# Layer loops of all five engines written out in Python, and the order of the vector engine's work inside the attention units

A Trainium2 kernel in raw Bass, reviewed for correctness before it was run.

## The reference

~~~python
import math
import jax, jax.numpy as jnp
from jax import lax
import numpy as np
D_MODEL = 1024
BATCH = 1
SEQ = 1024
DEPTH = 2
GRID_W = 64
Q_BLOCK = 128
HEAD_DIM = 64
N_HEADS_A = 8
N_KV_A = 2
N_HEADS_B = 4
MLA_Q_RANK = 192
MLA_KV_RANK = 128
MLA_NOPE = 64
MLA_ROPE = 32
MLA_V = 64
N_HEADS_C = 4
DIFF_QK = 32
DIFF_V = 64
D_FF = 2816
CONV_W = 3
ROPE_BASE = 10000.0
EPS = 1e-6
A_WIDTH = N_HEADS_A * HEAD_DIM + 2 * N_KV_A * HEAD_DIM
B_WIDTH = MLA_Q_RANK + MLA_KV_RANK + MLA_ROPE
C_WIDTH = 2 * N_HEADS_C * 2 * DIFF_QK + N_HEADS_C * DIFF_V
IN_WIDTH = A_WIDTH + B_WIDTH + C_WIDTH
MIX_WIDTH = N_HEADS_A * HEAD_DIM + N_HEADS_B * MLA_V + N_HEADS_C * DIFF_V
kernel_name = 'hybrid_parallel_heads_encoder'
def rmsnorm(x, g):
    xf = x.astype(jnp.float32)
    y = xf * lax.rsqrt(jnp.mean(xf * xf, axis=-1, keepdims=True) + EPS)
    return (y * g.astype(jnp.float32)).astype(x.dtype)
def softmax_f32(logits, scale, dtype):
    return jax.nn.softmax(logits.astype(jnp.float32) * scale, axis=-1).astype(dtype)
def axial_rope_tables(rows, cols, dim):
    nf = dim // 4
    inv = ROPE_BASE ** (-jnp.arange(nf, dtype=jnp.float32) / nf)
    ar = rows.astype(jnp.float32)[:, None] * inv
    ac = cols.astype(jnp.float32)[:, None] * inv
    return (jnp.cos(ar), jnp.sin(ar), jnp.cos(ac), jnp.sin(ac))
def _rotate(v, c, s):
    h = v.shape[-1] // 2
    v1, v2 = v[..., :h], v[..., h:]
    return jnp.concatenate([v1 * c - v2 * s, v2 * c + v1 * s], axis=-1)
def apply_axial_rope(x, tabs):
    S = x.shape[1]
    shp = (S,) + (1,) * (x.ndim - 3) + (-1,)
    cr, sr, cc, sc = [t.reshape(shp) for t in tabs]
    xf = x.astype(jnp.float32)
    half = x.shape[-1] // 2
    out = jnp.concatenate([_rotate(xf[..., :half], cr, sr), _rotate(xf[..., half:], cc, sc)], axis=-1)
    return out.astype(x.dtype)
def to_blocks(x):
    B, S = x.shape[:2]
    return jnp.moveaxis(x.reshape((B, S // Q_BLOCK, Q_BLOCK) + x.shape[2:]), 1, 0)
def from_blocks(o):
    nb, B, blk = o.shape[:3]
    return jnp.moveaxis(o, 0, 1).reshape((B, nb * blk) + o.shape[3:])
def gqa_axial_mixer(qa, ka, va, q_gain, k_gain, tabs):
    B, S, _ = qa.shape
    G = N_HEADS_A // N_KV_A
    q = apply_axial_rope(rmsnorm(qa.reshape(B, S, N_HEADS_A, HEAD_DIM), q_gain), tabs)
    k = apply_axial_rope(rmsnorm(ka.reshape(B, S, N_KV_A, HEAD_DIM), k_gain), tabs)
    v = va.reshape(B, S, N_KV_A, HEAD_DIM)
    scale = HEAD_DIM ** -0.5
    def block(qb):
        qg = qb.reshape(qb.shape[0], Q_BLOCK, N_KV_A, G, HEAD_DIM)
        logits = jnp.einsum('bqkgd,bskd->bkgqs', qg, k)
        p = softmax_f32(logits, scale, v.dtype)
        o = jnp.einsum('bkgqs,bskd->bqkgd', p, v)
        return o.reshape(qb.shape[0], Q_BLOCK, N_HEADS_A * HEAD_DIM)
    return from_blocks(lax.map(block, to_blocks(q)))
def mla_mixer(cq, ckv, kr, q_gain, w_uq, kv_gain, w_ukv, tabs):
    B, S, _ = cq.shape
    q = (rmsnorm(cq, q_gain) @ w_uq).reshape(B, S, N_HEADS_B, MLA_NOPE + MLA_ROPE)
    qn = q[..., :MLA_NOPE]
    qr = apply_axial_rope(q[..., MLA_NOPE:], tabs)
    kv = (rmsnorm(ckv, kv_gain) @ w_ukv).reshape(B, S, N_HEADS_B, MLA_NOPE + MLA_V)
    kn, v = kv[..., :MLA_NOPE], kv[..., MLA_NOPE:]
    kr = apply_axial_rope(kr, tabs)
    scale = (MLA_NOPE + MLA_ROPE) ** -0.5
    def block(args):
        qnb, qrb = args
        logits = jnp.einsum('bqhd,bshd->bhqs', qnb, kn) + jnp.einsum('bqhr,bsr->bhqs', qrb, kr)
        p = softmax_f32(logits, scale, v.dtype)
        return jnp.einsum('bhqs,bshe->bqhe', p, v)
    o = from_blocks(lax.map(block, (to_blocks(qn), to_blocks(qr))))
    return o.reshape(B, S, N_HEADS_B * MLA_V)
def diff_alibi_mixer(qc, kc, vc, lq1, lk1, lq2, lk2, subln, lam_init, pos):
    B, S, _ = qc.shape
    q = qc.reshape(B, S, N_HEADS_C, 2, DIFF_QK)
    k = kc.reshape(B, S, N_HEADS_C, 2, DIFF_QK)
    v = vc.reshape(B, S, N_HEADS_C, DIFF_V)
    f32 = jnp.float32
    lam = (jnp.exp(jnp.sum(lq1.astype(f32) * lk1.astype(f32)))
           - jnp.exp(jnp.sum(lq2.astype(f32) * lk2.astype(f32))) + lam_init)
    slopes = 2.0 ** (-8.0 * jnp.arange(1, N_HEADS_C + 1, dtype=f32) / N_HEADS_C)
    scale = DIFF_QK ** -0.5
    def block(args):
        qb, qp = args
        logits = jnp.einsum('bqhid,bshid->bhiqs', qb, k).astype(f32) * scale
        bias = -slopes[:, None, None, None] * jnp.abs(qp[:, None] - pos[None, :])[None, None]
        p = jax.nn.softmax(logits + bias, axis=-1)
        a = (p[:, :, 0] - lam * p[:, :, 1]).astype(v.dtype)
        return jnp.einsum('bhqs,bshe->bqhe', a, v)
    o = from_blocks(lax.map(block, (to_blocks(q), pos.reshape(S // Q_BLOCK, Q_BLOCK))))
    o = rmsnorm(o, subln) * (1.0 - lam_init)
    return o.reshape(B, S, N_HEADS_C * DIFF_V)
def conv_gated_mlp(h, w_up, conv_w, conv_b, w_down):
    u = h @ w_up
    up = jnp.pad(u, ((0, 0), (1, 1), (0, 0)))
    u = up[:, :-2] * conv_w[0] + up[:, 1:-1] * conv_w[1] + up[:, 2:] * conv_w[2] + conv_b
    g, val = u[..., :D_FF], u[..., D_FF:]
    return (jax.nn.silu(g) * val) @ w_down
def setup_inputs(seed: int = 0) -> dict:
    key = jax.random.key(seed)
    ks = jax.random.split(key, 21)
    def nrm(k, shape, scale):
        return scale * jax.random.normal(k, shape, jnp.float32)
    def gain(k, shape):
        return 1.0 + 0.02 * jax.random.normal(k, shape, jnp.float32)
    L = DEPTH
    return dict(
        x=jax.random.normal(ks[0], (BATCH, SEQ, D_MODEL), jnp.float32),
        norm_attn=gain(ks[1], (L, D_MODEL)),
        w_in=nrm(ks[2], (L, D_MODEL, IN_WIDTH), D_MODEL ** -0.5),
        q_norm_a=gain(ks[3], (L, HEAD_DIM)),
        k_norm_a=gain(ks[4], (L, HEAD_DIM)),
        q_a_norm_b=gain(ks[5], (L, MLA_Q_RANK)),
        w_uq_b=nrm(ks[6], (L, MLA_Q_RANK, N_HEADS_B * (MLA_NOPE + MLA_ROPE)), MLA_Q_RANK ** -0.5),
        kv_a_norm_b=gain(ks[7], (L, MLA_KV_RANK)),
        w_ukv_b=nrm(ks[8], (L, MLA_KV_RANK, N_HEADS_B * (MLA_NOPE + MLA_V)), MLA_KV_RANK ** -0.5),
        lambda_q1_c=nrm(ks[9], (L, DIFF_QK), 0.1),
        lambda_k1_c=nrm(ks[10], (L, DIFF_QK), 0.1),
        lambda_q2_c=nrm(ks[11], (L, DIFF_QK), 0.1),
        lambda_k2_c=nrm(ks[12], (L, DIFF_QK), 0.1),
        subln_c=gain(ks[13], (L, DIFF_V)),
        w_out=nrm(ks[14], (L, MIX_WIDTH, D_MODEL), MIX_WIDTH ** -0.5),
        norm_ffn=gain(ks[15], (L, D_MODEL)),
        w_up=nrm(ks[16], (L, D_MODEL, 2 * D_FF), D_MODEL ** -0.5),
        conv_w=nrm(ks[17], (L, CONV_W, 2 * D_FF), CONV_W ** -0.5),
        conv_b=nrm(ks[18], (L, 2 * D_FF), 0.01),
        w_down=nrm(ks[19], (L, D_FF, D_MODEL), D_FF ** -0.5),
        final_norm=gain(ks[20], (D_MODEL,)),
    )
def reference(x, norm_attn, w_in, q_norm_a, k_norm_a, q_a_norm_b, w_uq_b, kv_a_norm_b, w_ukv_b,
              lambda_q1_c, lambda_k1_c, lambda_q2_c, lambda_k2_c, subln_c, w_out,
              norm_ffn, w_up, conv_w, conv_b, w_down, final_norm):
    B, S, _ = x.shape
    ROWS = S // GRID_W
    rows = jnp.repeat(jnp.arange(ROWS, dtype=jnp.int32), GRID_W)
    cols = jnp.tile(jnp.arange(GRID_W, dtype=jnp.int32), ROWS)
    tabs_a = axial_rope_tables(rows, cols, HEAD_DIM)
    tabs_b = axial_rope_tables(rows, cols, MLA_ROPE)
    pos = jnp.arange(S, dtype=jnp.float32)
    sizes = [N_HEADS_A * HEAD_DIM, N_KV_A * HEAD_DIM, N_KV_A * HEAD_DIM,
             MLA_Q_RANK, MLA_KV_RANK, MLA_ROPE,
             N_HEADS_C * 2 * DIFF_QK, N_HEADS_C * 2 * DIFF_QK, N_HEADS_C * DIFF_V]
    splits = [int(c) for c in np.cumsum(sizes)[:-1]]
    for l in range(DEPTH):
        lam_init = 0.8 - 0.6 * math.exp(-0.3 * l)
        h = rmsnorm(x, norm_attn[l])
        z = h @ w_in[l]
        qa, ka, va, cq, ckv, kr, qc, kc, vc = jnp.split(z, splits, axis=-1)
        o_a = gqa_axial_mixer(qa, ka, va, q_norm_a[l], k_norm_a[l], tabs_a)
        o_b = mla_mixer(cq, ckv, kr, q_a_norm_b[l], w_uq_b[l], kv_a_norm_b[l], w_ukv_b[l], tabs_b)
        o_c = diff_alibi_mixer(qc, kc, vc, lambda_q1_c[l], lambda_k1_c[l], lambda_q2_c[l],
                               lambda_k2_c[l], subln_c[l], lam_init, pos)
        x = x + jnp.concatenate([o_a, o_b, o_c], axis=-1) @ w_out[l]
        h = rmsnorm(x, norm_ffn[l])
        x = x + conv_gated_mlp(h, w_up[l], conv_w[l], conv_b[l], w_down[l])
    return rmsnorm(x, final_norm)
_drawn_inputs = setup_inputs
def setup_inputs(seed=0):
    import zlib
    import numpy as np
    out = dict(_drawn_inputs(seed))
    spreads = {}
    factors = {'norm_attn': 2.745,
     'q_norm_a': 8.0,
     'k_norm_a': 8.0,
     'q_a_norm_b': 8.0,
     'kv_a_norm_b': 8.0,
     'lambda_q1_c': 4.842,
     'lambda_k1_c': 8.0,
     'subln_c': 5.061,
     'norm_ffn': 2.681,
     'conv_b': 5.476,
     'final_norm': 2.952}
    for name, (base, spread) in spreads.items():
        noise = np.random.default_rng([zlib.crc32(name.encode()), seed]).standard_normal(out[name].shape)
        drawn = base * np.exp(spread * noise) if base else spread * noise
        out[name] = __import__('jax').numpy.asarray(drawn.astype(out[name].dtype))
    for name, factor in factors.items():
        out[name] = (out[name] * factor).astype(out[name].dtype)
    return out
~~~

## The kernel before

This version passed the check below.

Parts that the change does not touch are left out, as marked.

~~~python
from contextlib import ExitStack
import numpy as np
import concourse.bass as bass
from concourse import mybir
F32 = mybir.dt.float32
F32R = mybir.dt.float32r
F16 = mybir.dt.float16
ALU = mybir.AluOpType
ACT = mybir.ActivationFunctionType
AX = mybir.AxisListType
P = 128
L, T, D = 2, 1024, 1024
KT = D // P
TT = T // P
HALF = 512
HD = 64
NA, NKV, NB, NC = 8, 2, 4, 4
QR, KVR, NOPE, ROPE = 192, 128, 64, 32
CQK = 32
FF = 2816
FT = FF // P
GROUPS = FT // 2
EPS = 1e-6
GRID_W = 64
A_Q, A_K, A_V = 0, 512, 640
B_CQ, B_CKV, B_KR = 768, 960, 1088
C_Q, C_K, C_V = 1120, 1376, 1632
TILES = [("cq0", B_CQ), ("cqr", B_CQ + P), ("ckv", B_CKV)]
TILES += [("cq_", C_Q), ("aq", A_Q), ("ck_", C_K), ("aq", A_Q + P), ("cq_", C_Q + P), ("aq", A_Q + 2 * P), ("ck_", C_K + P), ("aq", A_Q + 3 * P)]
TILES += [("ak", A_K), ("vc", C_V), ("vc", C_V + P), ("va", A_V)]
NT = len(TILES)
CQ1 = QR - P
KR0, KR1 = CQ1, CQ1 + ROPE
ITEMS = [0, 1, 2, "uq", "ukv"] + list(range(3, NT))
NI = len(ITEMS)
A_TILES = [t for t in range(NT) if TILES[t][0] in ("aq", "ak")]
C_TILES = [t for t in range(NT) if TILES[t][0] in ("cq_", "ck_")]
JOBS = {0: [("sx", 0)], 2: [("scq", 0)], 3: [("sckv", 0)], 4: [("uq", 0), ("uq", 1), ("uq", 2)], 5: [("sa", 4), ("ukv", 0), ("ukv", 1)],
        6: [("ukv", 2), ("ukv", 3)], 7: [("sa", 6)], 8: [("tr", 0), ("tr", 1)], 9: [("sa", 8)], 11: [("sa", 10)], 12: [("sa", 11)],
        13: [("tv", 12)], 14: [("tv", 13), ("tv", 14)]}
JOB_LIST = [j for t in range(NT) for j in JOBS.get(t, [])]
NJ = len(JOB_LIST)
AHEAD = {2: 3}
SQUARED = [0, 1, 2] + A_TILES
OUTS = [1] + A_TILES
EVENTS = {3: [("z", 3)], 4: [("uq", 1), ("uq", 2), ("kr", 1)], 5: [("uq", 0), ("z", 5), ("ukv", 0), ("ukv", 1), ("z", 4)],
          7: [("z", 7), ("z", 6)], 8: [("tr", 0), ("tr", 1)], 9: [("z", 9), ("z", 8)], 11: [("z", 10)], 12: [("z", 11)],
          13: [("tv", 12)], 14: [("tv", 13), ("tv", 14)]}
EVENT_LIST = [e_ for t in range(NT) for e_ in EVENTS.get(t, [])]
WHOLE = [("tv", 12), ("tv", 13)]
SPLITS = [e_ for e_ in EVENT_LIST if e_ not in WHOLE]
EARLY = EVENT_LIST.index(("z", 4)) + 1
SLOTS = 5
SLOT_OF = [n % SLOTS if n < EARLY else n % 2 for n in range(len(EVENT_LIST))]
V_NEXT, V_FFN, V_QG, V_KG, V_CQG, V_CKVG, V_SUB, V_LAM = 0, 8, 16, 17, 18, 20, 21, 22
V_CONV = V_LAM + 4 * CQK
V_LI = V_CONV + 4 * 2 * FT
VW = V_LI + 2
C_ID, C_ONE, C_BLK, C_SC, C_EPS = 0, P, 2 * P, 3 * P, 3 * P + 4
CW = C_EPS + 2
DW = 2 * T - P
SLOPES = [2.0 ** (-8.0 * (h + 1) / NC) for h in range(NC)]
SCALE_B = (NOPE + ROPE) ** -0.5
SCALE_C = CQK ** -0.5
HEADS = [("B", h) for h in range(NB)] + [("C", h) for h in range(NC)] + [("A", h) for h in range(NA)]
HEAD0 = {"B": 0, "C": NB, "A": NB + NC}
MIX0 = {"A": 0, "B": NA // 2, "C": (NA + NB) // 2}
NU = 2 * len(HEADS)
U_C, U_A = 2 * HEAD0["C"], 2 * HEAD0["A"]
NAB = 2 * (NA + NB)
def items_before(u):
    return 4 * u + 4 * (min(u, U_A) - U_C) if u > U_C else 4 * u
NS = items_before(NU)
STEP_OF = {3: {1: 1, 3: 2, 5: 3}, 4: {0: 0, 1: 1, 3: 2, 5: 3}, 6: {0: 2, 1: 3, 2: 4, 3: 5, 4: 6, 5: 7}}
EARLY_STEP_OF = {"A": {7: 0}, "B": {7: 0}, "C": {6: 0, 7: 1}}
EXP_STEP_OF = {3: {0: 0, 2: 1, 4: 2, 6: 3}, 4: {1: 0, 2: 1, 4: 2, 6: 3}, 6: {0: 1, 1: 2, 2: 3, 3: 4, 4: 5, 5: 6, 6: 7}}
MIX_STEPS = {1: 0, 4: 1, 6: 2, 7: 3}
POOL_MIXES = (0,)
DVE_MIXES = tuple(q for q in range(4) if q not in POOL_MIXES)
NPM, NDM = len(POOL_MIXES), len(DVE_MIXES)
OUT_ORDER = (0, 1, 2, 4, 5, 6, 7, 3)
LOADS = {"A": 6, "B": 8, "C": 16}
STEPS = {"dve layer": 171, "dve units": 0, "dve quad": 12}
QUAD = 4
QUADS = 4
PT_CREDIT, EXP_CREDIT, AV_CREDIT, O_CREDIT, N_CREDIT, MIX_CREDIT = 2, 2, 4, 2, 1, 1
LAG = 3
NPT = 4
def build(nc, x_in, first_gain, w_in, w_uq, w_ukv, w_out, w_up, w_down, vecs, consts, dist, rope_a, rope_b, out):
    def dram(name, shape):
        return nc.dram_tensor(name, shape, F32).ap()
# ... lines 92 to 98 left out
    with ctx:
        def sb(stack, name, shape, dt=F32):
            return stack.enter_context(nc.sbuf_tensor(name, shape, dt))
# ... lines 102 to 151 left out
        ps = ctx.enter_context(nc.psum_tensor("ps", [P, 8, HALF], F32))
        def sem(name):
            return ctx.enter_context(nc.semaphore(name))
# ... lines 155 to 205 left out
        RAWS = [raw_dmas(NI - 2 + (NI + p) % 2) for p in range(2)]
        def ring_dmas(n):
            return sum(1 if EVENT_LIST[m] in WHOLE else 2 for m in range(n + 1) if SLOT_OF[m] == SLOT_OF[n])
        RINGS = [ring_dmas(max(n for n in range(len(EVENT_LIST)) if SLOT_OF[n] == p)) for p in range(SLOTS)]
# ... lines 210 to 220 left out
        FREED = [x for x in JOB_LIST if x not in SPLITS or x == ("uq", 0)]
        def free_no(kind, a):
            return FREED.index((kind, a)) + 1
        READY = [x for x in JOB_LIST if x[0] not in ("scq", "sckv", "sa")]
        NR = len(READY)
# ... lines 226 to 236 left out
        LOADED, VALUES = [0, 0], [0, 0]
# ... lines 238 to 262 left out
        LOOP_K = 4
        LOOPS = 3
# ... lines 265 to 271 left out
        def run_units(fn, eng, step=None, after_first=None, loop="dve units"):
# ... lines 273 to 277 left out
            settle(eng)
            with eng.Fori(0, LOOPS) as j:
                was = step.enter(j, loop) if step else None
                for k in range(LOOP_0 + 1, LOOP_0 + LOOP_K + 1):
# ... lines 282 to 286 left out
        def run_steps(fn, eng, step=None):
            for q in range(QUAD):
                fn(0, q)
            with eng.Fori(1, 1 + QUADS) as m:
                was = step.enter(m, "dve quad", 1) if step else None
                for q in range(QUAD):
                    fn(m, q)
            if step:
                step.leave(was, "dve quad", QUADS)
            for q in range(FT - QUAD * (1 + QUADS)):
                fn(1 + QUADS, q)
        def part_rows(x):
            low, high = slice(0, HD), slice(HD, P)
            return (low, high) if x["par"] == 0 else (high, low)
        def mix_at(t_, x):
            p0, c0 = HD * x["par"], x["half"] * HALF
            return t_[p0:p0 + HD, bass.ds(x["tile"], 1), c0:c0 + HALF].rearrange("p a n -> p (a n)")
        block = ctx.enter_context(nc.Block())
        @block.sync
        def _(sp):
            sp.dma_start(cst[:, :], consts).then_inc(const_loaded, 16)
            sp.dma_start(gain0[:, :], first_gain).then_inc(const_loaded, 16)
            for m in range(TT):
                sp.dma_start(stage[m], x_in[m * P:(m + 1) * P, :]).then_inc(x_loaded, 16)
            def raw_load(l, n, wait=True, row=None):
                row = l if row is None else row
                if wait:
                    sp.wait_ge(w_lo, l * NI + n - 1)
                    settle(sp)
                it, w, full = ITEMS[n], wslot(wraw, n % 2), wraw_full[n % 2]
                if it == "uq":
                    sp.dma_start(w[:, 0:384], w_uq[bass.ds(row, 1), 0:P, :].rearrange("a p n -> p (a n)")).then_inc(full, 16)
                    sp.dma_start(w[0:QR - P, 384:768], w_uq[bass.ds(row, 1), P:QR, :].rearrange("a p n -> p (a n)")).then_inc(full, 16)
                elif it == "ukv":
                    sp.dma_start(w[:, 0:512], w_ukv[bass.ds(row, 1), :, :].rearrange("a p n -> p (a n)")).then_inc(full, 16)
                else:
                    sp.dma_start(w, w_in[bass.ds(row, 1), it, :, :].rearrange("a p n -> p (a n)")).then_inc(full, 16)
            for n in range(4):
                raw_load(0, n, wait=n >= 2)
            meet(sp, 0, 0)
            with sp.Fori(0, L) as l:
                sp.dma_start(vec[:, :], vecs[bass.ds(l, 1), :, :].rearrange("a p n -> p (a n)")).then_inc(vec_loaded, 16)
                for i in range(2):
                    sp.dma_start(ra[:, i, :], rope_a[i]).then_inc(rope_loaded, 16)
                    sp.dma_start(rb_[:, i, :], rope_b[i]).then_inc(rope_loaded, 16)
                sp.dma_start(x_d.rearrange("k p t -> p k t"), xT[:, :, :]).then_inc(x_stored, 16)
                def store_event(kind, a):
                    n = event_no(kind, a)
                    stored = ring_stored[SLOT_OF[n]]
                    if (kind, a) in WHOLE:
                        sp.wait_ge(job_free, l * len(FREED) + free_no(kind, a))
                        i = [t for t in range(NT) if TILES[t][0] == "vc"].index(a)
                        sp.dma_start(vc_d.rearrange("(m p) c -> p m c", p=P)[:, :, i * P:(i + 1) * P],
                                     ring(kind, a, 0).bitcast(F32).rearrange("p (m c) -> p m c", m=TT)).then_inc(stored, 16)
                        return
                    for s, ready in enumerate((split_hi, split_lo)):
                        sp.wait_ge(ready, l * len(SPLITS) + split_no(kind, a))
                        src = ring(kind, a, s).bitcast(F32)
                        if kind in ("tr", "tv"):
                            c0 = 0 if kind == "tv" else (1 + a) * P
                            sp.dma_start(v_d[s].rearrange("(m p) c -> p m c", p=P)[:, :, c0:c0 + P],
                                         src.rearrange("p (m c) -> p m c", m=TT)).then_inc(stored, 16)
                        elif kind == "uq":
                            dst = qr_d[s] if a == 0 else qn_d[s, (a - 1) * P:a * P, :]
                            sp.dma_start(dst, src).then_inc(stored, 16)
                        elif kind == "ukv":
                            sp.dma_start(kn_d[s, a * P:(a + 1) * P, :], src).then_inc(stored, 16)
                        elif kind == "kr":
                            sp.dma_start(kr_d[s], src[KR0:KR1, :]).then_inc(stored, 16)
                        else:
                            name = TILES[a][0]
                            i = [t for t in range(NT) if TILES[t][0] == name].index(a)
                            dst = {"aq": qa_d, "ak": ka_d, "cq_": qc_d, "ck_": kc_d}[name]
                            sp.dma_start(dst[s, i * P:(i + 1) * P, :], src).then_inc(stored, 16)
# ... lines 361 to 454 left out
                for f in range(3):
                    load_up(f)
                with sp.Fori(1, GROUPS - 1) as i:
                    load_up(i * 2 + 1)
                    load_up(i * 2 + 2)
# ... lines 460 to 463 left out
                settle(sp)
                for n in range(4):
                    raw_load(l + 1, n, wait=n >= 2, row=(l + 1) % L)
                meet(sp, l, 1)
                settle(sp)
            for t in range(KT):
                sp.wait_ge(fin_copied, t + 1)
                sp.dma_start(out.rearrange("(m p) d -> p m d", p=P)[:, :, t * P:(t + 1) * P],
                             out_slot(t).rearrange("p (m d) -> p m d", m=TT)).then_inc(out_stored[t % 4], 16)
            for s in out_stored:
                sp.wait_ge(s, 16 * KT // 4)
        @block.gpsimd
        def _(pool):
            def add_squares(n0, s0, sq_bufs):
                for t in range(1, KT):
                    pool.wait_ge(x_squared, n0 + t + 1)
                    if t > 1:
                        pool.wait_ge(sq_added, s0 + t - 1)
                    pool.tensor_tensor(rstd[:, :], rstd[:, :], sq_bufs[t % len(sq_bufs)], ALU.add).then_inc(sq_added, 1)
            def lo_item(l, n):
                it, w = ITEMS[n], wslot(wraw, n % 2)
                pool.wait_ge(w_hi, l * NI + n + 1)
                if it == "uq":
                    pool.tensor_tensor(wql[:, 0, :], w[:, 0:384], wqh[:, 0, :].bitcast(F32), ALU.subtract)
                    pool.tensor_tensor(wql[0:64, 1, :], w[0:64, 384:768], wqh[0:64, 1, :].bitcast(F32), ALU.subtract).then_inc(w_lo, 1)
                elif it == "ukv":
                    pool.tensor_tensor(wkl[:, :], w[:, 0:512], wkh[:, :].bitcast(F32), ALU.subtract).then_inc(w_lo, 1)
                else:
                    pool.tensor_tensor(wslot(w0l, it % 2), w, wslot(w0h, it % 2).bitcast(F32), ALU.subtract).then_inc(w_lo, 1)
            for n in range(2):
                lo_item(0, n)
            add_squares(0, 0, [sq[:, :]])
            meet(pool, 0, 0)
            with pool.Fori(0, L) as l:
                for n in range(2, NI):
                    lo_item(l, n)
                def scale_output(x):
                    rows = slice(HD * x["par"], HD * x["par"] + HD)
                    if x["group"] == "C":
                        return
                    pool.wait_ge(o_read, l * NAB + x["ab"] + 1 + O_CREDIT)
                    pool.wait_ge(norm_copied, l * NU + x["u"] + 1 + N_CREDIT)
                    pool.tensor_tensor(osum[rows, :], osum[rows, :], nrm[rows, :], ALU.mult).then_inc(o_ready, 1)
                    pool.wait_ge(o_ready, l * NU + x["u"] + 1 + O_CREDIT)
                def lo_mix(x):
                    rows = slice(HD * x["par"], HD * x["par"] + HD)
                    pool.wait_ge(mix_hi, l * NU + x["u"] + 1)
                    pool.tensor_tensor(mix_at(xgl, x), osum[rows, :], mix_at(xgh, x).bitcast(F32), ALU.subtract).then_inc(mix_lo, 1)
                    pool.wait_ge(mix_lo, l * NU + x["u"] + 1 + MIX_CREDIT)
                def mix_maps(x, q):
                    b, n = x["half"], l * (2 * NC * NPM) + NPM * (x["u"] - U_C) + POOL_MIXES.index(q) + 1
                    pool.wait_ge(ratio_done, n)
                    settle(pool)
                    pool.tensor_scalar(second_map(q), second_map(q), rinv[:, b, 2 * q + 1:2 * q + 2], None, ALU.mult).then_inc(map_scaled, 1)
                    pool.wait_ge(map_scaled, n)
                    pool.tensor_tensor(prob[:, b, q, :], second_map(q), prob[:, b, q, :], ALU.add).then_inc(mixed_first, 1)
                    pool.wait_ge(mixed_first, n)
                def sum_c():
                    for c in range(2):
                        pool.tensor_tensor(prob1a[:, c, :], xgh[:, 6 + c, :].bitcast(F32), xgl[:, 6 + c, :].bitcast(F32), ALU.add).then_inc(c_summed, 1)
                def pool_unit(x, prev, nx, after):
                    if x["k"] == NU - 2:
                        sum_c()
                    second = nx and nx["group"] == "C"
                    if second:
                        mix_maps(nx, POOL_MIXES[0])
                    if prev:
                        scale_output(prev)
                    if second:
                        for q in POOL_MIXES[1:]:
                            mix_maps(nx, q)
                    if prev:
                        lo_mix(prev)
# ... lines 537 to 567 left out
                for n in range(2):
                    lo_item(l + 1, n)
                add_squares(l * 16 + 16, l * 14 + 14, [cv[:, 0, :], cv[:, 1, :]])
                meet(pool, l, 1)
        @block.scalar
        def _(act):
            def gained(t, gain, final):
                act.wait_ge(*final)
                act.activation(xgh[:, t, :], xT[:, t, :], ACT.Identity, scale=gain[:, t:t + 1]).then_inc(xg_hi, 1)
            def square(t, final, s0, *bufs):
                act.wait_ge(*final)
                if t > len(bufs):
                    act.wait_ge(sq_added, s0 + t - len(bufs))
                act.activation(rstd[:, :] if t == 0 else bufs[t % len(bufs)], xT[:, t, :], ACT.Square).then_inc(x_squared, 1)
            def hi_item(l, n, wait=True):
                it, w = ITEMS[n], wslot(wraw, n % 2)
                act.wait_ge(wraw_full[n % 2], (l * RAWS[n % 2] + raw_dmas(n)) * 16)
                if it == "uq":
                    act.activation(wqh[:, 0, :], w[:, 0:384], ACT.Copy)
                    act.activation(wqh[0:64, 1, :], w[0:64, 384:768], ACT.Copy).then_inc(w_hi, 1)
                elif it == "ukv":
                    act.activation(wkh[:, :], w[:, 0:512], ACT.Copy).then_inc(w_hi, 1)
                else:
                    if wait:
                        act.wait_ge(proj_done, l * NT + it - 1)
                    act.activation(wslot(w0h, it % 2), w, ACT.Copy).then_inc(w_hi, 1)
            for n in range(2):
                hi_item(0, n, wait=False)
            act.wait_ge(const_loaded, 32)
            for t in range(KT):
                gained(t, gain0, (x_final, t + 1))
                square(t, (x_final, t + 1), 0, sq[:, :])
            meet(act, 0, 0)
            with act.Fori(0, L) as l:
                def root(j, dst, scale, bias=eps):
                    act.activation(two(dst), ps[:, 4 + 2 * (j % 2):6 + 2 * (j % 2), :], ACT.Sqrt, bias=bias, scale=scale).then_inc(job_free, 1)
                def ring_free(kind, a):
                    n = event_no(kind, a)
                    before = [m for m in range(n) if SLOT_OF[m] == SLOT_OF[n]]
                    if before:
                        act.wait_ge(ring_stored[SLOT_OF[n]], (l * RINGS[SLOT_OF[n]] + ring_dmas(before[-1])) * 16)
                    elif SLOT_OF[n] >= 2:
                        act.wait_ge(x_stored, l * 16 + 16)
                def hi_event(kind, a):
                    rows = slice(0, P)
                    if kind == "uq":
                        act.wait_ge(roped, l + 1)
                        src = e[:, 0, :]
                    elif kind == "kr":
                        act.wait_ge(out_ready, l * len(OUTS) + out_no(a))
                        src, rows = e[:, 1, :], slice(KR0, KR1)
                    else:
                        src = z[:, a % 2, :]
                        if a in OUTS:
                            act.wait_ge(out_ready, l * len(OUTS) + out_no(a))
                        else:
                            act.wait_ge(z_ready, l * NT + a + 1)
                    ring_free(kind, a)
                    act.activation(ring(kind, a, 0)[rows, :], src[rows, :], ACT.Copy).then_inc(split_hi, 1)
                def job(kind, a):
                    j = job_no(kind, a)
                    if kind in ("scq", "sckv", "sa"):
                        act.wait_ge(sq_free, l * len(SQUARED) + {"scq": 2, "sckv": 3}.get(kind) if kind != "sa" else l * len(SQUARED) + SQUARED.index(a) + 1)
                    else:
                        act.wait_ge(job_ready, l * NR + ready_no(kind, a) + 1)
                    src = ps[:, 4 + 2 * (j % 2):6 + 2 * (j % 2), :]
                    if kind in ("sx", "scq", "sckv", "sa"):
# ... lines 635 to 723 left out
                def hi_mix(x):
                    act.wait_ge(o_ready, l * NU + x["u"] + 1 + O_CREDIT)
                    rows = slice(HD * x["par"], HD * x["par"] + HD)
                    act.activation(mix_at(xgh, x), osum[rows, :], ACT.Copy).then_inc(mix_hi, 1)
                def act_unit(x, prev, nx, after):
                    for s in range(8):
                        second = nx and nx["group"] == "C"
                        item = EXP_STEP_OF[own_items(nx)].get(s) if nx else None
                        if second and item is not None:
                            exp_item(nx, item)
                        if s == 7 and after and after["group"] == "C":
                            exp_item(after, 0)
                        act.wait_ge(trans_done, l * (8 * NU) + x["u"] * 8 + s + 1)
                        act.wait_ge(av_done, l * (8 * NU) + x["u"] * 8 + s + 1 - NPT + AV_CREDIT)
                        act.activation((ptf if x["group"] == "C" else pth)[:, s % NPT, :], ps[:, 4 + s % 2, :], ACT.Copy).then_inc(pt_hi, 1)
                        if not second and item is not None:
                            exp_item(nx, item)
                        if s == 3 and prev:
                            copy_part(prev)
# ... lines 743 to 829 left out
                act.wait_ge(up_done, l * (4 * FT) + 4 * FT)
                for n in range(2):
                    hi_item(l + 1, n, wait=False)
                for t in range(KT):
                    final = (y_done, (l + 1) * (16 * GROUPS) - 16 + 2 * t + 2)
                    gained(t, vec[:, V_NEXT:V_NEXT + KT], final)
                    square(t, final, l * 14 + 14, cv[:, 0, :], cv[:, 1, :])
                meet(act, l, 1)
            act.wait_ge(stat_done, L + 1)
            act.activation(r[:, 0:TT], ps[:, 4, 0:TT], ACT.Sqrt, bias=eps, scale=1.0 / D).then_inc(root_done, 1)
            for t in range(KT):
                if t >= 2:
                    act.wait_ge(fin_trans, t - 1)
                act.activation(z[:, t % 2, :], xT[:, t, :], ACT.Identity, scale=vec[:, V_NEXT + t:V_NEXT + t + 1]).then_inc(fin_ready, 1)
        @block.vector
        def _(dve):
            step = Steps(dve, dve_step)
            for s, n in ((pt_lo, PT_CREDIT), (exp_done, EXP_CREDIT), (av_done, AV_CREDIT), (o_read, O_CREDIT), (o_ready, O_CREDIT), (norm_copied, N_CREDIT), (mix_lo, MIX_CREDIT)):
                for c in range(n):
                    dve.memset(small[64:65, 6:7], 0.0).then_inc(s, 1)
                    dve.wait_ge(s, c + 1)
            def lo_gained(t, n, gain):
                dve.wait_ge(xg_hi, n)
                dve.scalar_tensor_tensor(xgl[:, t, :], xT[:, t, :], gain[:, t:t + 1], xgh[:, t, :].bitcast(F32),
                                         ALU.mult, ALU.subtract).then_inc(xg_lo, 1)
            dve.wait_ge(const_loaded, 32)
            for t in range(KT):
                dve.wait_ge(xt_done, t + 1)
                dve.tensor_copy(two(xT[:, t, :]), ps[:, 2 * (t % 2):2 * (t % 2) + 2, :]).then_inc(x_final, 1)
                if t:
                    lo_gained(t - 1, t, gain0)
            lo_gained(KT - 1, KT, gain0)
            meet(dve, 0, 0)
            with dve.Fori(0, L) as l:
                was = step.enter(l, "dve layer")
                def evacuate(t):
                    dve.wait_ge(proj_done, l * NT + t + 1)
                    zz = ckv if t == 2 else z[:, t % 2, :]
                    if t == 2:
                        dve.wait_ge(x_stored, l * 16 + 16)
                    if ("z", t - 2) in SPLITS:
                        dve.wait_ge(split_lo, l * len(SPLITS) + split_no("z", t - 2))
                    if t == 14:
                        dve.wait_ge(job_ready, l * NR + ready_no("tv", 12) + 1)
                    if t == 1:
                        dve.tensor_tensor(two(z[0:CQ1, 1, :]), ps[0:CQ1, 2:4, :], two(rstd[0:CQ1, :]), ALU.mult)
                        dve.tensor_tensor(two(e[KR0:KR1, 1, :]), ps[KR0:KR1, 2:4, :], two(rstd[KR0:KR1, :]), ALU.mult).then_inc(z_ready, 1)
                        dve.wait_ge(z_ready, l * NT + t + 1)
                        return
                    for b in range(2):
                        src, dst, rs = ps[:, 2 * (t % 2) + b, :], zz[:, b * HALF:(b + 1) * HALF], rstd[:, b * HALF:(b + 1) * HALF]
                        if TILES[t][0] == "cq_":
                            i = C_TILES.index(t) // 2
                            ins = dve.scalar_tensor_tensor(dst, src, cst[:, C_SC + i:C_SC + i + 1], rs, ALU.mult, ALU.mult)
                        else:
                            ins = dve.tensor_tensor(dst, src, rs, ALU.mult)
                    ins.then_inc(z_ready, 1)
                    dve.wait_ge(z_ready, l * NT + t + 1)
                def rope(v, tab, r0, r1, shift, other):
                    mask = [j // (2 * shift) * 2 * shift + (j + shift) % (2 * shift) for j in range(32)]
                    settle(dve)
                    step(dve.stream_shuffle(other[r0:r1, :], v[r0:r1, :], mask))
                    step(dve.tensor_tensor(other[r0:r1, :], other[r0:r1, :], tab[r0:r1, 1, :], ALU.mult))
                    step(dve.tensor_tensor(v[r0:r1, :], v[r0:r1, :], tab[r0:r1, 0, :], ALU.mult))
                    return dve.tensor_tensor(v[r0:r1, :], v[r0:r1, :], other[r0:r1, :], ALU.add)
                def latent(t, slot, gain, rows):
                    zz = ckv if t == 2 else z[0:rows, t, :]
# ... lines 897 to 984 left out
                def mix_weight():
                    dve.wait_ge(lam_exp, l + 1)
                    step(dve.tensor_tensor(small[:, 4:5], small[:, 3:4], small[:, 2:3], ALU.subtract))
                    step(dve.tensor_tensor(small[:, 4:5], small[:, 4:5], vec[:, V_LI:V_LI + 1], ALU.subtract))
                def mix_maps(x, i):
                    b = x["half"]
                    dve.wait_ge(exp_done, l * NS + x["item0"] + 2 * i + 2 + EXP_CREDIT)
                    a, c = slice(2 * i, 2 * i + 1), slice(2 * i + 1, 2 * i + 2)
                    step(dve.reciprocal(rinv[:, b, c], rsum[:, b, c]))
                    ratio = dve.tensor_scalar(rinv[:, b, c], rsum[:, b, a], small[:, 4:5], rinv[:, b, c], ALU.mult, ALU.mult)
                    if i in POOL_MIXES:
                        ratio.then_inc(ratio_done, 1)
                        return
                    step(ratio)
                    dve.scalar_tensor_tensor(prob[:, b, i, :], second_map(i), rinv[:, b, c], prob[:, b, i, :],
                                             ALU.mult, ALU.add).then_inc(mixed, 1)
                def reciprocal_sums(x):
                    b = x["half"]
                    sums = rsum[:, b, 0:8:2] if x["group"] == "C" else rsum[:, b, 0:4]
                    dve.wait_ge(exp_done, l * NS + x["item0"] + x["items"] + EXP_CREDIT)
                    if x["k"]:
                        dve.wait_ge(norm_done, l * NU + x["u"])
                    dve.reciprocal(dinv[:, 0:4], sums).then_inc(dinv_done, 1)
                def sum_output(x):
                    rows, there = slice(HD * x["par"], HD * x["par"] + HD), part_rows(x)[1]
                    if x["group"] == "C":
                        dve.wait_ge(av_done, l * (8 * NU) + x["u"] * 8 + 8 + AV_CREDIT)
                        dve.wait_ge(norm_copied, l * NU + x["u"] + 1 + N_CREDIT)
                        dve.wait_ge(mix_lo, l * NU + x["u"] + MIX_CREDIT)
                        dve.tensor_tensor(osum[rows, :], ps[rows, 6 + x["half"], :], nrm[rows, :], ALU.mult).then_inc(o_ready, 1)
                        return
                    dve.wait_ge(part_copied, l * NAB + x["ab"] + 1)
                    dve.tensor_tensor(osum[rows, :], ps[there, 6 + x["half"], :], osum[there, :], ALU.add).then_inc(o_read, 1)
                def dve_unit(x, prev, nx, after):
                    for s in range(8):
                        if nx and s in STEP_OF[own_items(nx)]:
                            max_item(nx, STEP_OF[own_items(nx)][s])
                        if after and s in EARLY_STEP_OF[after["group"]]:
                            max_item(after, EARLY_STEP_OF[after["group"]][s])
                        if nx and nx["group"] == "C" and s in MIX_STEPS:
                            mix_maps(nx, MIX_STEPS[s])
                        if x["group"] != "C":
                            dve.wait_ge(pt_hi, l * (8 * NU) + x["u"] * 8 + s + 1)
                            dve.tensor_tensor(ptl[:, s % NPT, :], ps[:, 4 + s % 2, :], pth[:, s % NPT, :].bitcast(F32), ALU.subtract).then_inc(pt_lo, 1)
                        if s == (1 if x["group"] == "C" else 0):
                            reciprocal_sums(x)
                        if s == 3 and prev:
                            sum_output(prev)
                        if x["k"] == NU - 1 and s == 5:
                            dve.wait_ge(c_root, l + 1)
                            dve.reciprocal(cinv[:, :], croot[:, :]).then_inc(c_inverted, 1)
                def scale_c(c):
                    dve.wait_ge(c_spread, l * 2 + c + 1)
                    dve.scalar_tensor_tensor(two(prob1b[:, c, :]), two(prob1a[:, c, :]), small[:, 5:6], ps[:, 2 * c:2 * c + 2, :],
                                             ALU.mult, ALU.mult).then_inc(c_normed, 1)
                def lo_c(c):
                    dve.wait_ge(c_hi, l * 2 + c + 1)
                    dve.tensor_tensor(xgl[:, 6 + c, :], prob1b[:, c, :], xgh[:, 6 + c, :].bitcast(F32), ALU.subtract).then_inc(c_lo, 1)
                for i in range(2, 4):
                    max_item(unit(0), i)
                run_units(dve_unit, dve, step, after_first=mix_weight)
                scale_c(0)
                scale_c(1)
                sum_output(unit(NU - 1))
                lo_c(0)
                lo_c(1)
                step(dve.memset(u[:, :, 0:1], 0.0))
                step(dve.memset(u[:, :, T + 1:T + 2], 0.0))
                for t in range(KT):
                    dve.wait_ge(op_done, l * KT + t + 1)
                    dve.wait_ge(x_back[t], l * 16 + 16)
                    dve.tensor_tensor(two(xT[:, t, :]), ps[:, 2 * (t % 2):2 * (t % 2) + 2, :], two(xT[:, t, :]), ALU.add).then_inc(x_final, 1)
                for t in range(KT):
# ... lines 1058 to 1136 left out
                        dve.wait_ge(y_done, l * (16 * GROUPS) + 16 * (GROUPS - 1) + j + 1)
                        if j > 2:
                            lo_gained(j // 2 - 1, l * 16 + 16 + j // 2, vec[:, V_NEXT:V_NEXT + KT])
                lo_gained(KT - 1, l * 16 + 24, vec[:, V_NEXT:V_NEXT + KT])
                meet(dve, l, 1)
            step.leave(was, "dve layer", L)
            dve.wait_ge(root_done, L + 1)
            dve.reciprocal(r[:, TT:2 * TT], r[:, 0:TT]).then_inc(rstd_done, 1)
            dve.wait_ge(rstd_done, L + 1)
            for t in range(KT):
                dve.wait_ge(fin_trans, t + 1)
                if t >= 4:
                    dve.wait_ge(out_stored[t % 4], 16 * (t // 4))
                dve.tensor_tensor(out_slot(t).rearrange("p (m d) -> p m d", m=TT),
                                  ps[:, 2 * (t % 2):2 * (t % 2) + 2, :].rearrange("p b (m d) -> p (b m) d", m=4),
                                  r[:, TT:2 * TT].unsqueeze(2).to_broadcast([P, TT, P]), ALU.mult).then_inc(fin_copied, 1)
        @block.tensor
        def _(pe):
            pe.wait_ge(const_loaded, 32)
            for t in range(KT):
                if t == 0:
                    pe.wait_ge(x_loaded, 16 * TT)
                if t >= 2:
                    pe.wait_ge(x_final, t - 1)
                for m in range(TT):
                    ins = pe.transpose(ps[:, 2 * (t % 2) + m // 4, (m % 4) * P:(m % 4 + 1) * P], stage[m][:, t * P:(t + 1) * P], ident)
                ins.then_inc(xt_done, 1)
            pe.drain().then_inc(fence, 1)
            def three(outs, wh_, wl_, xh, xl, start, stop):
                for n, (a, x_) in enumerate(((wh_, xh), (wl_, xh), (wh_, xl))):
                    for b in range(2):
                        ins = pe.matmul(outs[b], a, x_[:, b * HALF:(b + 1) * HALF], start=start and n == 0, stop=stop and n == 2)
                return ins
            with pe.Fori(0, L) as l:
                def project(t):
                    pe.wait_ge(w_lo, l * NI + item_no(t) + 1)
                    if t >= 2:
                        pe.wait_ge(z_ready, l * NT + t - 1)
                    if t == 0:
                        pe.wait_ge(x_final, l * KT + KT)
                    outs = [ps[:, 2 * (t % 2) + b, :] for b in range(2)]
                    for k in range(KT):
                        if t == 0:
                            pe.wait_ge(xg_lo, l * 16 + k + 1)
                        ins = three(outs, wslot(w0h, t % 2)[:, k * P:(k + 1) * P], wslot(w0l, t % 2)[:, k * P:(k + 1) * P],
                                    xgh[:, k, :], xgl[:, k, :], k == 0, k == KT - 1)
                    ins.then_inc(proj_done, 1)
                def bank(j, b):
                    return ps[:, 4 + 2 * (j % 2) + b, :]
                def squares_sum(j, n, lhsT, src, start, stop):
                    pe.wait_ge(sq_ready, l * len(SQUARED) + n + 1)
                    for b in range(2):
                        ins = pe.matmul(bank(j, b), lhsT, src[:, b * HALF:(b + 1) * HALF], start=start, stop=stop)
                    return ins
                def job(kind, a):
                    j = job_no(kind, a)
                    if j >= 2:
                        if JOB_LIST[j - 2] in FREED:
                            pe.wait_ge(job_free, l * len(FREED) + free_no(*JOB_LIST[j - 2]))
                        else:
                            pe.wait_ge(split_lo, l * len(SPLITS) + split_no(*JOB_LIST[j - 2]))
                    if kind == "sx":
                        pe.wait_ge(sq_added, l * 14 + 7)
                        for b in range(2):
                            ins = pe.matmul(bank(j, b), ones, rstd[:, b * HALF:(b + 1) * HALF], start=True, stop=True)
                    elif kind == "scq":
                        squares_sum(j, 1, ones[0:64, :], sq[0:64, :], False, True).then_inc(sq_free, 1)
# ... lines 1204 to 1292 left out
                def spread_c(c):
# ... lines 1294 to 1296 left out
                    ins.then_inc(c_spread, 1)
                def pe_unit(x, prev, nx, after):
                    b = x["half"]
                    for s in range(8):
                        if nx and s in STEP_OF[own_items(nx)]:
                            score_item(nx, STEP_OF[own_items(nx)][s])
                        if after and s in EARLY_STEP_OF[after["group"]]:
                            score_item(after, EARLY_STEP_OF[after["group"]][s])
# ... lines 1305 to 1427 left out
def shape_constants():
# ... lines 1429 to 1440 left out
    def rope(dim, copies):
# ... lines 1442 to 1450 left out
        return np.stack([np.tile(np.concatenate(parts_c), (copies, 1)), np.tile(np.concatenate(parts_s), (copies, 1))]).astype(f)
# ... lines 1452 to 1454 left out
def kernel(**inputs):
    import concourse.bacc as bacc
    from concourse.bass_utils import run_bass_kernel_spmd
    f = np.float32
# ... lines 1459 to 1470 left out
    for i in range(L):
# ... lines 1472 to 1474 left out
        v[:, V_QG] = np.tile(a["q_norm_a"][i], 2)
        v[:, V_KG] = np.tile(a["k_norm_a"][i], 2)
# ... lines 1477 to 1479 left out
        v[:, V_SUB] = np.tile(a["subln_c"][i], 2)
# ... lines 1481 to 1489 left out
    aps = [nc.dram_tensor(f"in_{k}", v.shape, mybir.dt.from_np(v.dtype), kind="ExternalInput").ap() for k, v in arrays.items()]
    out = nc.dram_tensor("out_0", (T, D), F32, kind="ExternalOutput").ap()
# ... lines 1492 to 1495 left out
~~~

## The change

The two layers are now traced as straight-line code on every engine, so layer-dependent semaphore targets and DRAM rows become constants and the outer runtime loop disappears. The short inner loops over attention units and MLP quads stay dynamic. In the vector engine's unit schedule, the last differential-attention map mix of the next unit moves ahead of the row-max work at step 7, so the mixed map is ready sooner.

~~~diff
--- before.py
+++ after.py
@@ -323,9 +323,9 @@
                     sp.dma_start(w, w_in[bass.ds(row, 1), it, :, :].rearrange("a p n -> p (a n)")).then_inc(full, 16)
             for n in range(4):
                 raw_load(0, n, wait=n >= 2)
             meet(sp, 0, 0)
-            with sp.Fori(0, L) as l:
+            for l in range(L):
                 sp.dma_start(vec[:, :], vecs[bass.ds(l, 1), :, :].rearrange("a p n -> p (a n)")).then_inc(vec_loaded, 16)
                 for i in range(2):
                     sp.dma_start(ra[:, i, :], rope_a[i]).then_inc(rope_loaded, 16)
                     sp.dma_start(rb_[:, i, :], rope_b[i]).then_inc(rope_loaded, 16)
@@ -493,9 +493,9 @@
             for n in range(2):
                 lo_item(0, n)
             add_squares(0, 0, [sq[:, :]])
             meet(pool, 0, 0)
-            with pool.Fori(0, L) as l:
+            for l in range(L):
                 for n in range(2, NI):
                     lo_item(l, n)
                 def scale_output(x):
                     rows = slice(HD * x["par"], HD * x["par"] + HD)
@@ -597,9 +597,9 @@
             for t in range(KT):
                 gained(t, gain0, (x_final, t + 1))
                 square(t, (x_final, t + 1), 0, sq[:, :])
             meet(act, 0, 0)
-            with act.Fori(0, L) as l:
+            for l in range(L):
                 def root(j, dst, scale, bias=eps):
                     act.activation(two(dst), ps[:, 4 + 2 * (j % 2):6 + 2 * (j % 2), :], ACT.Sqrt, bias=bias, scale=scale).then_inc(job_free, 1)
                 def ring_free(kind, a):
                     n = event_no(kind, a)
@@ -859,9 +859,9 @@
                 if t:
                     lo_gained(t - 1, t, gain0)
             lo_gained(KT - 1, KT, gain0)
             meet(dve, 0, 0)
-            with dve.Fori(0, L) as l:
+            for l in range(L):
                 was = step.enter(l, "dve layer")
                 def evacuate(t):
                     dve.wait_ge(proj_done, l * NT + t + 1)
                     zz = ckv if t == 2 else z[:, t % 2, :]
@@ -1016,13 +1016,16 @@
                     dve.wait_ge(part_copied, l * NAB + x["ab"] + 1)
                     dve.tensor_tensor(osum[rows, :], ps[there, 6 + x["half"], :], osum[there, :], ALU.add).then_inc(o_read, 1)
                 def dve_unit(x, prev, nx, after):
                     for s in range(8):
+                        second = nx and nx["group"] == "C"
+                        if second and s == 7:
+                            mix_maps(nx, MIX_STEPS[s])
                         if nx and s in STEP_OF[own_items(nx)]:
                             max_item(nx, STEP_OF[own_items(nx)][s])
                         if after and s in EARLY_STEP_OF[after["group"]]:
                             max_item(after, EARLY_STEP_OF[after["group"]][s])
-                        if nx and nx["group"] == "C" and s in MIX_STEPS:
+                        if second and s in MIX_STEPS and s < 7:
                             mix_maps(nx, MIX_STEPS[s])
                         if x["group"] != "C":
                             dve.wait_ge(pt_hi, l * (8 * NU) + x["u"] * 8 + s + 1)
                             dve.tensor_tensor(ptl[:, s % NPT, :], ps[:, 4 + s % 2, :], pth[:, s % NPT, :].bitcast(F32), ALU.subtract).then_inc(pt_lo, 1)
@@ -1166,9 +1169,9 @@
                 for n, (a, x_) in enumerate(((wh_, xh), (wl_, xh), (wh_, xl))):
                     for b in range(2):
                         ins = pe.matmul(outs[b], a, x_[:, b * HALF:(b + 1) * HALF], start=start and n == 0, stop=stop and n == 2)
                 return ins
-            with pe.Fori(0, L) as l:
+            for l in range(L):
                 def project(t):
                     pe.wait_ge(w_lo, l * NI + item_no(t) + 1)
                     if t >= 2:
                         pe.wait_ge(z_ready, l * NT + t - 1)
~~~

## The check

The check is the build for the chip, then a run in the instruction-level simulator with its race detector on. The run must end, and the outputs must be finite and agree with the reference within bounds. The ways it can end:

A. it passes
B. a data race: two accesses to the same memory (SBUF, PSUM or DRAM) that nothing orders, a PSUM bank conflict among them
C. a semaphore race: a wait that different increments can meet, or an increment or clear that is not ordered with a wait and can change what the wait sees
D. deadlock or hang: instructions wait on each other for ever, whether the build finds the cycle, the simulator stops, or the run times out
E. NaN or inf turns up in an output or on the way
F. wrong values: finite, but they differ from the reference by more than the check allows
G. a read of memory that was never written or still holds another tile's data, or an access out of bounds
H. the build refuses the kernel: no space, an operand or instruction that the hardware rules do not allow, or a check of the builder such as low-precision accumulation
I. the chip stops the program with an error

## The review, before the run

**Mix order at step 7.** `mix_maps(nx, 3)` waits for `exp_done` at `x["item0"] + 8`, which is all eight exponentials of `nx`.
- ACT issues item 7 at its step 6 (`EXP_STEP_OF[6]` has `6: 7`), before that step's copy.
- That exponential needs row-max item 7, which DVE issues at step 5 (`STEP_OF[6]` has `5: 7`).
- Nothing before it needs `max_item(after, 1)` or `max_item(after, 0)`, the calls that now come later at step 7. No cycle is visible.
- Each map is still mixed once: `s == 7` goes first, and `s < 7` takes maps 0, 1 and 2. The `mixed` and `ratio_done` counts are unchanged.
- `rinv[:, b, 7:8]` and `prob[:, b, 3, :]` are guarded by the same `exp_done` wait and the same `step` waits as before.

**Layer index as an integer.** `bass.ds(l, 1)`, `(l + 1) % L` and targets such as `l * NI + n - 1` all have integer values.
- Sums with inner-loop values, such as `l * (8 * NU) + x["u"] * 8 + s + 1`, become integer plus expression. The builder very likely accepts that.
- The nested functions are defined and called within the same trip, so closures over `l` see the right value.
- `raw_load`, `hi_item` and `lo_item` for layer `l + 1` run as often as before. `meet(…, l, 1)` still closes each trip on the engines where it is visible.
- Buffers reused across layers (`vec`, `wraw`, `xT`, the ring slots) keep their waits, so no new race or uninitialised read appears.

**The step counter of DVE.** This is the place that deserves the least trust. `step = Steps(dve, dve_step)` keeps a count while the code is traced. `step(ins)` evidently increments `dve_step` and makes DVE wait for the count reached.

For a runtime loop the body is traced once. `step.enter(l, "dve layer")` therefore adds `l * 171` to the expected count, and `step.leave(was, "dve layer", L)` after the loop moves the count on by all trips. The quad loop shows the same protocol: one `enter(m, "dve quad", 1)`, one traced body, one `leave(was, "dve quad", QUADS)`.

The table value is a whole layer's total:
- The MLP accounts for 22 × 3 = 66 steps, since a quad of four has 12.
- The mixes account for 8 units × 7 = 56.
- `mix_weight` accounts for 2 and the two `u` memsets for 2.
- The remaining 45 fit the rope, norm and lambda code.

Now the body is traced twice, with `enter` called twice and `leave` once:
- Trip 0 adds 0 × 171, and its traced steps bring the running count to 171. The semaphore really reaches 171.
- Trip 1 adds 1 × 171 on top of a count that already holds 171. Its first `step` should wait for 172 but waits for about 343.
- Only DVE increments `dve_step` in the code shown, and DVE stops at that wait with the semaphore at 172.

The other engines then stop on results that DVE never produces, such as `roped` or `z_ready`. `was` is also overwritten in trip 1, but that matters only after the loop, where no `step` is called.

The body of `Steps` is not shown. The layer unroll is safe only if `enter` discards the count traced so far. That would not fit a nested quad loop whose offset must add to the layer's. An assertion inside `leave` could instead stop the build, but the second `was` would still show a difference of 171.

**Other points.** Matmul start and stop flags, dtypes, PSUM banks and numerics are untouched. The doubled instruction stream does not threaten on-chip space in SBUF or PSUM. The Trainium skill's page "Debugging Trainium Hangs" names an unsatisfiable semaphore wait as a usual cause of a hang, and this wait has that shape.

Chances: A 20%, B 3%, C 2%, D 69%, E 0.5%, F 1.5%, G 1%, H 2.5%, I 0.5%.

Forecast: D

## The result

The version deadlocked.

~~~text
DeadlockException: Deadlock detected!
simulate(): machine quiescent with 29 timeline(s) still parked — deadlock:
  core 0 I-1377: parked on SemWait { wait: SyncWait { sync_type: semaphore, id: 118, ant_name: Some("w_hi"), wait_mode: sem_ge_imm, wait_value: Some(24), wait_reg: None }, receive_overhead_ns: 35 }
  core 0 I-1379: parked on DeviceAcquire { device: Engine { engine: Pool, component: WAIT_STAGE }, role: OTHER, parts: DeviceParts { mask: 65535, mode: 0 } }
  core 0 I-1381: parked on DeviceAcquire { device: Engine { engine: Pool, component: WAIT_STAGE }, role: OTHER, parts: DeviceParts { mask: 65535, mode: 0 } }
  core 0 I-1383: parked on DeviceAcquire { device: Engine { engine: Pool, component: WAIT_STAGE }, role: OTHER, parts: DeviceParts { mask: 65535, mode: 0 } }
  core 0 I-1385: parked on DeviceAcquire { device: Engine { engine: Pool, component: WAIT_STAGE }, role: OTHER, parts: DeviceParts { mask: 65535, mode: 0 } }
  core 0 I-1387: parked on DeviceAcquire { device: Engine { engine: Pool, component: WAIT_STAGE }, role: OTHER, parts: DeviceParts { mask: 65535, mode: 0 } }
  core 0 I-1389: parked on DeviceAcquire { device: Engine { engine: Pool, component: WAIT_STAGE }, role: OTHER, parts: DeviceParts { mask: 65535, mode: 0 } }
  core 0 I-1391: parked on DeviceAcquire { device: Engine { engine: Pool, component: WAIT_STAGE }, role: OTHER, parts: DeviceParts { mask: 65535, mode: 0 } }
  core 0 I-1393: parked on DeviceAcquire { device: Engine { engine: Pool, component: WAIT_STAGE }, role: OTHER, parts: DeviceParts { mask: 65535, mode: 0 } }
  core 0 I-1401: parked on DeviceAcquire { device: Engine { engine: Pool, component: ISSUE_QUEUE }, role: OTHER, parts: DeviceParts { mask: 65535, mode: 0 } }
  core 0 I-15414: parked on DeviceAcquire { device: Engine { engine: PE, component: WAIT_STAGE }, role: OTHER, parts: DeviceParts { mask: 65535, mode: 0 } }
  core 0 I-15414: parked on SemWait { wait: SyncWait { sync_type: semaphore, id: 122, ant_name: Some("sq_ready"), wait_mode: sem_ge_imm, wait_value: Some(11), wait_reg: None }, receive_overhead_ns: 29 }
  core 0 I-15415: parked on DeviceAcquire { device: Engine { engine: PE, component: WAIT_STAGE }, role: OTHER, parts: DeviceParts { mask: 65535, mode: 0 } }
  core 0 I-15417: parked on DeviceAcquire { device: Engine { engine: PE, component: WAIT_STAGE }, role: OTHER, parts: DeviceParts { mask: 65535, mode: 0 } }
  core 0 I-3603: parked on SemWait { wait: SyncWait { sync_type: semaphore, id: 121, ant_name: Some("z_ready"), wait_m
~~~

## The repair

A later version passed the same check. Against the failing version:

~~~diff
--- before.py
+++ after.py
@@ -74,19 +74,19 @@
 STEP_OF = {3: {1: 1, 3: 2, 5: 3}, 4: {0: 0, 1: 1, 3: 2, 5: 3}, 6: {0: 2, 1: 3, 2: 4, 3: 5, 4: 6, 5: 7}}
 EARLY_STEP_OF = {"A": {7: 0}, "B": {7: 0}, "C": {6: 0, 7: 1}}
 EXP_STEP_OF = {3: {0: 0, 2: 1, 4: 2, 6: 3}, 4: {1: 0, 2: 1, 4: 2, 6: 3}, 6: {0: 1, 1: 2, 2: 3, 3: 4, 4: 5, 5: 6, 6: 7}}
 MIX_STEPS = {1: 0, 4: 1, 6: 2, 7: 3}
 POOL_MIXES = (0,)
 DVE_MIXES = tuple(q for q in range(4) if q not in POOL_MIXES)
 NPM, NDM = len(POOL_MIXES), len(DVE_MIXES)
 OUT_ORDER = (0, 1, 2, 4, 5, 6, 7, 3)
 LOADS = {"A": 6, "B": 8, "C": 16}
-STEPS = {"dve layer": 171, "dve units": 0, "dve quad": 12}
+STEPS = {"dve units": 0, "dve quad": 12}
 QUAD = 4
 QUADS = 4
 PT_CREDIT, EXP_CREDIT, AV_CREDIT, O_CREDIT, N_CREDIT, MIX_CREDIT = 2, 2, 4, 2, 1, 1
 LAG = 3
 NPT = 4
 def build(nc, x_in, first_gain, w_in, w_uq, w_ukv, w_out, w_up, w_down, vecs, consts, dist, rope_a, rope_b, out):
     def dram(name, shape):
         return nc.dram_tensor(name, shape, F32).ap()
     qa_d, ka_d = dram("qa_d", (2, NA * HD, T)), dram("ka_d", (2, NKV * HD, T))
@@ -855,19 +855,18 @@
             dve.wait_ge(const_loaded, 32)
             for t in range(KT):
                 dve.wait_ge(xt_done, t + 1)
                 dve.tensor_copy(two(xT[:, t, :]), ps[:, 2 * (t % 2):2 * (t % 2) + 2, :]).then_inc(x_final, 1)
                 if t:
                     lo_gained(t - 1, t, gain0)
             lo_gained(KT - 1, KT, gain0)
             meet(dve, 0, 0)
             for l in range(L):
-                was = step.enter(l, "dve layer")
                 def evacuate(t):
                     dve.wait_ge(proj_done, l * NT + t + 1)
                     zz = ckv if t == 2 else z[:, t % 2, :]
                     if t == 2:
                         dve.wait_ge(x_stored, l * 16 + 16)
                     if ("z", t - 2) in SPLITS:
                         dve.wait_ge(split_lo, l * len(SPLITS) + split_no("z", t - 2))
                     if t == 14:
                         dve.wait_ge(job_ready, l * NR + ready_no("tv", 12) + 1)
@@ -1136,19 +1135,18 @@
                 run_steps(dve_ffn, dve, step)
                 for j in range(16):
                     add_down(GROUPS - 1, j)
                     if j % 2:
                         dve.wait_ge(y_done, l * (16 * GROUPS) + 16 * (GROUPS - 1) + j + 1)
                         if j > 2:
                             lo_gained(j // 2 - 1, l * 16 + 16 + j // 2, vec[:, V_NEXT:V_NEXT + KT])
                 lo_gained(KT - 1, l * 16 + 24, vec[:, V_NEXT:V_NEXT + KT])
                 meet(dve, l, 1)
-            step.leave(was, "dve layer", L)
             dve.wait_ge(root_done, L + 1)
             dve.reciprocal(r[:, TT:2 * TT], r[:, 0:TT]).then_inc(rstd_done, 1)
             dve.wait_ge(rstd_done, L + 1)
             for t in range(KT):
                 dve.wait_ge(fin_trans, t + 1)
                 if t >= 4:
                     dve.wait_ge(out_stored[t % 4], 16 * (t // 4))
                 dve.tensor_tensor(out_slot(t).rearrange("p (m d) -> p m d", m=TT),
                                   ps[:, 2 * (t % 2):2 * (t % 2) + 2, :].rearrange("p b (m d) -> p (b m) d", m=4),
~~~

## Which parts matter

Each of these was run through the same check:

- only the part of the repair at lines 1145 to 1145 (from `step.leave(was, "dve layer", L)`) of the failing version: deadlocked, as before
- the repair without its part at lines 83 to 83 (from `STEPS = {"dve layer": 171, "dve units": 0, "dve quad": 12}`) of the failing version: passed the check

## Why

The fault is `was = step.enter(l, "dve layer")`, which stayed inside a loop that had become `for l in range(L):`.

`Steps` is not printed, so how it works is inferred from its uses. Each `step(...)` appears to count one instruction while the code is traced and to make the vector engine wait for that count. A runtime loop traces its body once, so `enter` must add the steps of earlier trips, which is `l` times `STEPS["dve layer"]`, or 171. After the loop, `leave` sets the count to the total over all trips. The version before passed with this, so 171 fits the steps of one layer.

The Python loop traces the body twice. In trip 0 `enter` adds nothing and the count runs to 171. In trip 1 the count already holds 171, and `enter` adds 1 × 171 again. On this reading the first step of trip 1 asks for 171 + 171 + 1 = 343, while its own increment brings the semaphore only to 172.

In code order the waiter is that early wait of trip 1. The increments still to come are later steps of the same engine, behind the wait, and at 171 a layer all of them together would bring the semaphore only to 342. The vector engine therefore waits for a value that nothing supplies.

The message agrees on the place.
- `NT` is 15 and `NI` is 17. The Pool wait `w_hi` for 24 is `l * NI + n + 1` with l = 1 and n = 6, which is `lo_item` of the second layer.
- `SQUARED` has 8 entries. The PE wait `sq_ready` for 11 is `l * len(SQUARED) + n + 1` with l = 1 and n = 2, the third square of the second layer.

The whole first layer had passed, and both engines stopped early in the second. Pool needs an increment that the scalar engine makes in `hi_item`. The lines that increment `sq_ready` are left out. These parked waits are later links of the stop. The chain from the vector engine to each of them cannot be followed fully in the printed lines.

In the repair, taking out `step.enter` is the part that decides. Removing only `step.leave(was, "dve layer", L)` still deadlocked, as expected for a call that comes after both trips. Taking out `enter` and `leave` while keeping the `STEPS` entry passed, so deleting `"dve layer": 171` is tidying.

Removing `enter` alone was not run. `leave` uses the `was` that `enter` assigns, so the two belong together.

This is a cure. With no layer offset, the traced count is the true count for layers written out one after the other, and the step waits remain. The quad loop keeps its own `enter` and `leave` because it is still a runtime loop.

The repair leaves the unrolled loops of all five engines and the new mix order in `dve_unit` as they were, and that version passed. Neither is the fault by itself.

The evidence does not settle the body of `Steps`, which step stopped first, or the figure 343. No wait on the step count is in the printed part of the message, and the `z_ready` line is cut off before its value.

## On a chip

Yes, if the step count works as inferred: the vector engine would wait for a count that no instruction supplies, so the kernel would hang until the runtime's timeout. This rests on the code and on the Trainium skill's page "Debugging Trainium Hangs", which lists unsatisfiable semaphore waits among the causes of kernel hangs. No chip run is shown.

## The review in hindsight

The review was right in letter and in cause. The deciding step was "Now the body is traced twice, with `enter` called twice and `leave` once". It read the protocol off the quad loop, carried it to the layer loop, and worked out the offset of 171 counted twice.

It also rightly closed the two visible suspects, the new mix order and the integer `l`. The repaired version keeps both and passes.

It named the unseen body of `Steps` as the condition for safety. It also allowed that an assertion in `leave` might stop the build instead. The run went as far as the simulator, and removing `leave` alone did not help.

Two details stay unproved. One is that the stop comes at the very first step of trip 1. The other is the value 343, since the printed message shows no wait on the step count.

## What to carry to other kernels

When a runtime loop is turned into a Python loop, look for every helper that keeps a count at trace time and was told about the loop. An offset of trips times steps per trip is right for a body traced once, and is counted twice when the body is traced for each trip. Remove the loop's entry and exit calls together, and keep those of inner loops that are still runtime loops. In a deadlock report, solve the printed wait values for the layer and item first, because the engines listed may be only later links of the stop.
